# A change to a kernel

A Trainium2 kernel in raw Bass. Each change is traced through the code before it is run; then its result is given, and at the end why.

## The inputs

From the reference program:

~~~python
D_MODEL = 1024
BATCH = 1
SEQ = 256
DEPTH = 1
CHUNK = 64
Q_BLOCK = 128
A_HEADS = 8
A_HEAD_DIM = 64
A_WIDTH = A_HEADS * A_HEAD_DIM
IDX_HEADS = 8
IDX_DIM = 64
IDX_TOPK_MAX = 256
B_HEADS = 4
B_QK_DIM = 64
B_V_DIM = 128
B_QK_WIDTH = B_HEADS * B_QK_DIM
B_WIDTH = B_HEADS * B_V_DIM
MIX_WIDTH = A_WIDTH + B_WIDTH
IN_WIDTH = 3 * A_WIDTH + IDX_HEADS * IDX_DIM + IDX_DIM + IDX_HEADS + 2 * B_QK_WIDTH + 2 * B_WIDTH
REL_BUCKETS = 32
REL_MAX_DIST = 128
N_EXPERTS = 32
TOP_K = 4
D_FF = 1024
SWIGLU_LIMIT = 7.0
SWIGLU_ALPHA = 1.702
ROPE_BASE = 10000.0
RMS_EPS = 1e-5
LN_EPS = 1e-6
kernel_name = "hybrid_dsa_retention_moe_block"
_drawn_inputs = setup_inputs
def setup_inputs(seed: int = 0) -> dict:
    key = jax.random.key(seed)
    ks = jax.random.split(key, 16)
    f32 = jnp.float32
    def nrm(k, shape, scale):
        return jax.random.normal(k, shape, f32) * scale
    return {
        "x": nrm(ks[0], (BATCH, SEQ, D_MODEL), 1.0),
        "norm1_gain": 1.0 + nrm(ks[1], (DEPTH, D_MODEL), 0.02),
        "w_in": nrm(ks[2], (DEPTH, D_MODEL, IN_WIDTH), D_MODEL ** -0.5),
        "rel_bias": nrm(ks[3], (REL_BUCKETS, A_HEADS), 0.5),
        "idx_k_ln_gain": 1.0 + nrm(ks[4], (DEPTH, IDX_DIM), 0.02),
        "idx_k_ln_bias": nrm(ks[5], (DEPTH, IDX_DIM), 0.02),
        "ret_gn_gain": 1.0 + nrm(ks[6], (DEPTH, B_WIDTH), 0.02),
        "w_out": nrm(ks[7], (DEPTH, MIX_WIDTH, D_MODEL), MIX_WIDTH ** -0.5),
        "norm2_gain": 1.0 + nrm(ks[8], (DEPTH, D_MODEL), 0.02),
        "w_router": nrm(ks[9], (DEPTH, D_MODEL, N_EXPERTS), D_MODEL ** -0.5),
        "b_router": nrm(ks[10], (DEPTH, N_EXPERTS), 0.01),
        "w_mlp1": nrm(ks[11], (DEPTH, N_EXPERTS, D_MODEL, 2 * D_FF), D_MODEL ** -0.5),
        "b_mlp1": nrm(ks[12], (DEPTH, N_EXPERTS, 2 * D_FF), 0.01),
        "w_mlp2": nrm(ks[13], (DEPTH, N_EXPERTS, D_FF, D_MODEL), D_FF ** -0.5),
        "b_mlp2": nrm(ks[14], (DEPTH, N_EXPERTS, D_MODEL), 0.01),
        "final_gain": 1.0 + nrm(ks[15], (D_MODEL,), 0.02),
    }
def setup_inputs(seed=0):
    import zlib
    import numpy as np
    out = dict(_drawn_inputs(seed))
    spreads = {}
    factors = {'b_mlp1': 8.0, 'b_mlp2': 8.0, 'final_gain': 2.863}
    for name, (base, spread) in spreads.items():
        noise = np.random.default_rng([zlib.crc32(name.encode()), seed]).standard_normal(out[name].shape)
        drawn = base * np.exp(spread * noise) if base else spread * noise
        out[name] = jnp.asarray(drawn.astype(out[name].dtype))
    for name, factor in factors.items():
        out[name] = (out[name] * factor).astype(out[name].dtype)
    return out
~~~

## The kernel

This version passes the check below. Parts that the changes do not touch are left out, as marked.

~~~python
import numpy as np
import concourse.bass as bass
from concourse import mybir
from contextlib import ExitStack
F32 = mybir.dt.float32
BF16 = mybir.dt.bfloat16
I32 = mybir.dt.int32
ALU = mybir.AluOpType
ACT = mybir.ActivationFunctionType
AX = mybir.AxisListType
P = 128
D = 1024
S = 256
TT = S // P
# ... lines 15 to 19 left out
NE, TOPK, FF = 32, 4, 1024
SLOTS = 64
HALVES = 14
# ... lines 23 to 47 left out
    before = (np.arange(P)[:, None] < np.arange(P)[None, :]).astype(np.float32)
# ... lines 49 to 55 left out
def hybrid_block(nc, x, norm1_gain, w_in, rel_bias, idx_k_ln_gain, idx_k_ln_bias, ret_gn_gain, w_out,
# ... lines 57 to 59 left out
    with ctx:
# ... lines 61 to 64 left out
        w1r = sb("w1r", [P, 16, 2048])
# ... lines 66 to 79 left out
        st = sb("st", [P, 112])
# ... lines 81 to 83 left out
        def carve(region, at, shape):
            n = int(np.prod(shape))
            v = region[:, at:at + n]
# ... lines 87 to 92 left out
        low = w1r[:, 8:12, :].rearrange("p a b -> p (a b)")
        high = w1r[:, 12:16, :].rearrange("p a b -> p (a b)")
        win = [w1r[:, 2 * i:2 * i + 2, :].rearrange("p a (k n) -> p (a k) n", k=4) for i in range(4)]
# ... lines 96 to 134 left out
        before, ones = carve(arena, 3400, [P]), carve(arena, 3528, [P])
# ... lines 136 to 142 left out
        ysb = carve(arena, 3840, [2, 512])
        gT = carve(arena, 4864, [2, S])
        actT = carve(arena, 5376, [4, P])
        gT_last = carve(arena, 768, [2, S])
# ... lines 147 to 149 left out
        fgb = w1r[:, 8, 0:1024]
        res = w1r[:, 9:10, :].rearrange("p a (t d) -> p (a t) d", t=TT)
        ps = ctx.enter_context(nc.psum_tensor("ps", [P, 8, 512], F32))
# ... lines 153 to 184 left out
        w1_in = [sem(f"w1_in{i}") for i in range(8)]
        w2_in = [sem(f"w2_in{i}") for i in range(2)]
        w1_half = [sem(f"w1_half{i}") for i in range(4)]
        w1_early = sem("w1_early")
        w2_last = [sem(f"w2_last{i}") for i in range(6)]
        w1_used = sem("w1_used"); w2_used = sem("w2_used")
# ... lines 191 to 194 left out
        act_tr = sem("act_tr"); actT_sb = sem("actT_sb"); y_sb = sem("y_sb")
        gT_tr = sem("gT_tr"); gT_sb = sem("gT_sb"); scattered = sem("scattered"); added = [sem(f"added{t}") for t in range(TT)]
        shifted = sem("shifted")
        y_dve = sem("y_dve"); part_sum = sem("part_sum"); based = sem("based"); fin_sq = sem("fin_sq"); fin_inv = sem("fin_inv"); fin_root = sem("fin_root"); res_ready = sem("res_ready")
        last_dma = sem("last_dma")
# ... lines 200 to 202 left out
        w1_v = w_mlp1[0].rearrange("e (c p i a) f -> e c i p (a f)", c=2, p=P, i=2)
# ... lines 204 to 208 left out
        def _(sp):
# ... lines 210 to 213 left out
            def load_w1(e, i, pair):
                sp.dma_start(w1r[:, 2 * pair:2 * pair + 2, :].rearrange("p a f -> p (a f)"), w1_v[e, i // 2, i % 2]).then_inc(w1_in[pair], 16)
# ... lines 216 to 231 left out
            sp.dma_start(w1r[:, 6, :], w1_v[0, 1, 1, :, 0:2048]).then_inc(w1_in[3], 16)
            sp.dma_start(w1r[:, 7, :], w1_v[2, 1, 1, :, 2048:4096]).then_inc(w1_in[3], 16)
# ... lines 234 to 260 left out
            sp.dma_start(w1_extra, w1_v[0, 1, 1, :, 2048:4096]).then_inc(w1_in[3], 16)
            def next_half(base, e, par, h):
                sp.wait_ge(w1_used, 8 * base + (8 * (e - 2) + 4 * h + 4))
                at = 8 * par + 4 * h
                sp.dma_start(w1r[:, at:at + 4, :].rearrange("p a f -> p (a f)"), w1_c[e, h]).then_inc(w1_half[2 * par + h], 16)
            def next_w1(base, e, par, pairs=range(4)):
                for i in pairs:
                    sp.wait_ge(w1_used, 8 * base + (8 * (e - 2) + 2 * i + 2))
                    load_w1(e, i, 4 * par + i)
# ... lines 270 to 273 left out
            def last_w2(base):
                for e, at in ((NE - 2, 0), (NE - 1, 4)):
                    sp.wait_ge(w1_used, 8 * base + 8 * (NE - 2) + at + 2)
                    sp.dma_start(w1r[:, at:at + 2, :].rearrange("p a f -> p (a f)"), w2_v[e, 0]).then_inc(w2_last[at // 2], 16)
                    sp.wait_ge(w1_used, 8 * base + 8 * (NE - 2) + at + 4)
                    if at == 0:
                        sp.dma_start(w1r[:, 2:4, :].rearrange("p a f -> p (a f)"), w2_v[e, 1]).then_inc(w2_last[1], 16)
                    else:
                        sp.dma_start(w1r[:, 6, :], w2_v[e, 1, :, 0:2048]).then_inc(w2_last[3], 16)
                        sp.dma_start(w1r[:, 7, 0:1024], w2_v[e, 1, :, 2048:3072]).then_inc(w2_last[4], 16)
                        sp.dma_start(w1r[:, 7, 1024:2048], w2_v[e, 1, :, 3072:4096]).then_inc(w2_last[5], 16)
            def rest_of_sweep(base):
                def ahead(e, x, par):
                    next_w2(base, e)
                    next_half(base, x, par, 0)
                    next_half(base, x, par, 1)
                def between(e, x, par):
# ... lines 291 to 306 stand in the diff
                next_w2(base, 4)
                with sp.Fori(3, 6) as m:
                    between(2 * m - 1, 2 * m + 1, 1)
                    between(2 * m, 2 * m + 2, 0)
                with sp.Fori(6, NE // 2 - 1) as m:
                    ahead(2 * m - 1, 2 * m + 1, 1)
                    ahead(2 * m, 2 * m + 2, 0)
                next_w1(base, NE - 1, 1)
                next_w2(base, NE - 3)
                last_w2(base)
            rest_of_sweep(0)
            sp.wait_ge(sweeps_ready, 1)
            n = sp.value_load(n_sweeps[0:1, 0:1], min_val=1, max_val=SWEEPS)
            with sp.If(n > 1):
                with sp.Fori(1, n) as r:
                    base = sp.snap(r * NE)
                    sp.wait_ge(w2_used, 4 * base)
                    next_w1(base, 0, 0)
                    next_w2(base, 0)
                    next_w1(base, 1, 1)
                    rest_of_sweep(base)
# ... lines 328 to 339 stand in the diff
            def link(ins):
                chain[0] += 1
                ins.then_inc(pool_chain, 1)
                pool.wait_ge(pool_chain, chain[0])
            for half in (slice(0, 64), slice(64, 128)):
                pool.dma_start(ln_rows[0:1, half], idx_k_ln_gain).then_inc(ln_in, 16)
                pool.dma_start(ln_rows[1:2, half], idx_k_ln_bias).then_inc(ln_in, 16)
            pool.dma_start(onehot[0:32, :], c_onehot).then_inc(rel_in, 16)
            pool.dma_start(relb[0:32, :], rel_bias).then_inc(rel_in, 16)
            pool.dma_start(rot, c_rot.rearrange("p (a t n) -> p a t n", a=2, t=TT)).then_inc(rot_in, 16)
# ... lines 350 to 355 left out
            for dst, which in ((xcos, 0), (xsin, 1)):
                for tt in range(TT):
                    tab = rot[:, which, tt:tt + 1, :].to_broadcast((P, 16, 32))
                    link(nc.gpsimd.tensor_tensor(dst[:, tt, :].rearrange("p (g n) -> p g n", n=32), raw[:, tt], tab, ALU.mult))
# ... lines 360 to 376 left out
        def _(act):
# ... lines 378 to 496 left out
            def sigmoid(base, e):
                act.wait_ge(glu_ready, base + e + 1)
                if not (isinstance(e, int) and e == 0 and isinstance(base, int)):
# ... lines 500 to 504 left out
            def take_y(base, e, par):
                act.wait_ge(w2_used, 4 * base + 4 * (e + 1))
                lo = 64 * par
                nc.scalar.activation(ysb[lo:lo + 64, 0, :], ps[lo:lo + 64, 4, :], ACT.Copy)
                hi = 64 - lo
                nc.scalar.activation(ysb[hi:hi + 64, 1, :], ps[hi:hi + 64, 5, :], ACT.Copy).then_inc(y_sb, 1)
            def take_y_half(base, e, par, bank=4):
                act.wait_ge(w2_used, 4 * base + 4 * (e + 1))
                lo = 64 * par
                nc.scalar.activation(ysb[lo:lo + 64, 0, :], ps[lo:lo + 64, bank, :], ACT.Copy).then_inc(y_sb, 1)
# ... lines 515 to 517 left out
            def take_gT(half_base, m, to=gT):
                act.wait_ge(gT_tr, half_base + m + 1)
                nc.scalar.activation(to, ps[:, 6, :].rearrange("p (a n) -> p a n", a=2), ACT.Copy).then_inc(gT_sb, 1)
            def step(base, hb, m, par, first=False, last=False):
                e = 2 * m + par
                if not (first and par == 0):
                    sigmoid(base, e - 1)
                take_hg(base, e + 1)
                if not (first and par == 0):
# ... lines 527 to 529 left out
                if not (first and par == 0) and not last:
                    take_y(base, e - 1, 1 - par)
            def final(base, hb):
                sigmoid(base, NE - 2)
                take_act(base, NE - 2, actT_30)
                take_gT(hb, NE // 2 - 1, gT_last)
# ... lines 536 to 541 left out
            def sweep(base, hb, start=False):
                if not start:
                    take_hg(base, 0)
                step(base, hb, 0, 0, first=True)
                if start:
                    take_gateT()
                step(base, hb, 0, 1, first=True)
                with act.Fori(1, NE // 2 - 1) as m:
                    step(base, hb, m, 0)
                    step(base, hb, m, 1)
                step(base, hb, NE // 2 - 1, 0, last=True)
                final(base, hb)
            sweep(0, 0, start=True)
            act.wait_ge(sweeps_ready, 1)
            n = act.value_load(n_sweeps[0:1, 0:1], min_val=1, max_val=SWEEPS)
            with act.If(n > 1):
                with act.Fori(1, n) as r:
                    sweep(act.snap(r * NE), act.snap(r * (NE // 2)))
# ... lines 560 to 575 stand in the diff
            v = nc.vector
            chain = [0]
            def link(ins):
                chain[0] += 1
                ins.then_inc(dve_chain, 1)
                dve.wait_ge(dve_chain, chain[0])
            v.memset(spare[:, 1:2], 1.0).then_inc(one_ready, 1)
            v.memset(zeros, 0.0).then_inc(zeros_ready, 1)
            v.memset(spare[:, 2:3], RMS_EPS).then_inc(eps_ready, 1)
            v.memset(ones_early, 1.0)
# ... lines 586 to 588 left out
            for g in range(4):
                t, k = g // 2, 4 * (g % 2)
                dve.wait_ge(xt_done, g + 1)
                v.tensor_tensor(hT[:, k:k + 4, P * t:P * t + P], ps[:, 4 + g, :].rearrange("p (k n) -> p k n", k=4),
                                cols[:, k:k + 4].rearrange("p (k a) -> p k a", a=1).to_broadcast((P, 4, P)),
                                ALU.mult).then_inc(hT_ready, 1)
# ... lines 595 to 597 left out
            link(v.tensor_scalar(st[:, 96:98], st[:, 6:8], -1.0, None, ALU.mult))
            link(v.tensor_scalar(st[:, 98:100], st[:, 6:8], DH ** -0.5, None, ALU.mult))
            for t in range(TT):
                ins = v.tensor_scalar(diag[:, t, :], ident, st[:, 6 + t:7 + t], None, ALU.mult)
# ... lines 602 to 611 left out
            for t in range(TT):
                v.tensor_scalar(kin[:, t, :].rearrange("p (a n) -> p a n", a=2),
                                kiw[:, t, 0:64].rearrange("p (a n) -> p a n", a=1).to_broadcast((P, 2, 64)),
                                mv[:, t, 0:1], st[:, 30 + t:31 + t], ALU.subtract, ALU.mult).then_inc(kin_ready, 1)
            for t in range(TT):
                link(v.tensor_scalar(kiw[:, t, 64:72], kiw[:, t, 64:72], st[:, 6 + t:7 + t], IDX_SCALE, ALU.mult, ALU.mult))
# ... lines 618 to 622 left out
            v.tensor_scalar(kiT, ps[:, 4, 0:S], cols[:, LNG:LNG + 1], cols[:, LNB:LNB + 1], ALU.mult, ALU.add).then_inc(kiT_sb, 1)
            for h in range(AH):
                dve.wait_ge(idx_relu, h // 2 + 1)
                hot = relu[:, (h // 2) % 2, h % 2, :]
                for t, (a, b) in enumerate(((0, P), (P, KW))):
                    w = kiw[:, t, 64 + h:65 + h]
                    if h == 0:
                        ins = v.tensor_scalar(score[:, a:b], hot[:, a:b], w, None, ALU.mult)
                    else:
                        ins = v.scalar_tensor_tensor(score[:, a:b], hot[:, a:b], w, score[:, a:b], ALU.mult, ALU.add)
# ... lines 633 to 648 left out
            v.tensor_scalar(left[:, 0:P], left[:, 0:P], -3.2e38, MASKED, ALU.is_gt, ALU.mult).then_inc(mask_ready, 1)
            v.tensor_scalar(left[:, P:KW], left[:, P:KW], -3.2e38, MASKED, ALU.is_gt, ALU.mult).then_inc(mask_ready, 1)
# ... lines 651 to 656 left out
            for e in range(2):
                ins = v.tensor_scalar(sel_z[:, e, :], pick[0:96, e:e + 1].to_broadcast((96, SLOTS)), 1.0, None, ALU.mult)
            ins.then_inc(late_consts, 1)
            for t in range(TT):
# ... lines 661 to 663 left out
                v.scalar_tensor_tensor(gb[:, t, :], ps[:, t, :], st[:, 6 + t:7 + t], gb[:, t, :], ALU.mult, ALU.mult).then_inc(g_silu, 1)
            dve.wait_ge(dec_in, 16)
            for h in range(BH):
                dve.wait_ge(ret_s, h // 2 + 1)
                v.tensor_tensor(sT[:, h, :], ps[:, 4 + h, 0:KW], dec[:, h, :], ALU.mult).then_inc(sT_sb, 1)
# ... lines 669 to 680 left out
            for t in range(TT):
                for h in range(BH):
                    j = 4 * t + h
                    ins = v.tensor_scalar(yb[:, t, BV * h:BV * h + BV], ps[:, 4 + t, BV * h:BV * h + BV], gm[:, j, 0:1],
                                          st[:, 80 + j:81 + j], ALU.subtract, ALU.mult)
                link(ins)
                v.tensor_tensor(yb[:, t, :], yb[:, t, :], gb[:, t, :], ALU.mult).then_inc(yb_ready, 1)
            dve.wait_ge(proj_done, 7)
            dve.wait_ge(row_sb, 1)
            for b in range(2):
                v.tensor_tensor(kaT[:, 2 * b:2 * b + 2, :], ps[:, b, :].rearrange("p (g n) -> p g n", g=2),
                                rstd_row.rearrange("p (a n) -> p a n", a=1).to_broadcast((P, 2, S)), ALU.mult).then_inc(ka_sb, 1)
            for b in range(2):
                dve.wait_ge(ob_tr, b + 1)
                v.tensor_tensor(mixT[:, 4 + 2 * b:6 + 2 * b, :], ps[:, 6 + b, :].rearrange("p (k n) -> p k n", k=2),
                                cols[:, GN + 2 * b:GN + 2 * b + 2].rearrange("p (k a) -> p k a", a=1).to_broadcast((P, 2, S)),
                                ALU.mult).then_inc(mixB_sb, 1)
            for h in range(AH):
                dve.wait_ge(log_mm, h // 2 + 1)
                dve.wait_ge(L_ready, h // 2 + 1)
                v.scalar_tensor_tensor(L[:, h, 0:P], ps[:, 4 + h % 4, 0:P], st[:, 98:99], L[:, h, 0:P], ALU.mult, ALU.add)
                v.scalar_tensor_tensor(L[:, h, P:KW], ps[:, 4 + h % 4, P:KW], st[:, 99:100], L[:, h, P:KW], ALU.mult, ALU.add).then_inc(log_sb, 1)
# ... lines 703 to 705 left out
                v.tensor_scalar(st[:, 16 + 2 * h:18 + 2 * h], st[:, 16 + 2 * h:18 + 2 * h], -1.0, None, ALU.mult).then_inc(nmax_ready, 1)
            for h in range(AH):
                dve.wait_ge(exp_done, h + 1)
                link(v.reciprocal(st[:, 48 + 2 * h:50 + 2 * h], st[:, 32 + 2 * h:34 + 2 * h]))
                v.tensor_scalar(L[:, h, 0:P], L[:, h, 0:P], st[:, 48 + 2 * h:49 + 2 * h], None, ALU.mult)
                v.tensor_scalar(L[:, h, P:KW], L[:, h, P:KW], st[:, 49 + 2 * h:50 + 2 * h], None, ALU.mult).then_inc(p_norm, 1)
# ... lines 712 to 726 left out
            def half2(t):
                dve.wait_ge(squared, 3 + 2 * t)
                v.tensor_scalar(st[:, 104 + t:105 + t], st[:, 100 + 2 * t:101 + 2 * t], 1.0 / D, RMS_EPS, ALU.mult, ALU.add).then_inc(first_half, 1)
# ... lines 730 to 735 left out
            def choose(t):
                dve.wait_ge(route_mm, t + 1)
                dve.wait_ge(norm2_ready, t + 1)
                link(v.scalar_tensor_tensor(lg[:, t, 0:NE], ps[:, 6 - 3 * t, 0:NE], st[:, 6 + t:7 + t], br[:, :], ALU.mult, ALU.add))
# ... lines 740 to 743 left out
                v.tensor_scalar(st[:, 8 + t:9 + t], top8[:, t, 0:1], -1.0, None, ALU.mult).then_inc(top_ready, 1)
            def place(t, mm_done, count):
                dve.wait_ge(mm_done, count)
                link(v.scalar_tensor_tensor(rank[:, t, :], ps[:, 6, 64 + NE * t:64 + NE * t + NE], FAR, chosen[:, t, :], ALU.add, ALU.mult))
                v.tensor_scalar(onehotP[:, 0, t, :], slotn, rank[:, t, 0:1], st[:, 6 + t:7 + t],
                                ALU.is_equal, ALU.mult).then_inc(first_pick, 1)
            dve.wait_ge(wr_in, 16)
            v.tensor_tensor(wr, wr, cols[:, G2:G2 + KD].rearrange("p (k a) -> p k a", a=1).to_broadcast((P, KD, NE)),
                            ALU.mult).then_inc(wr_ready, 1)
# ... lines 753 to 770 left out
            def gates():
                for t in range(TT):
                    dve.wait_ge(ex_done, t + 1)
                    link(v.reciprocal(st[:, 20 + t:21 + t], st[:, 10 + t:11 + t]))
                    v.scalar_tensor_tensor(gate[:, t, :], ex[:, t, :], st[:, 20 + t:21 + t], chosen[:, t, :], ALU.mult, ALU.mult).then_inc(gates_ready, 1)
# ... lines 776 to 783 left out
            def one_hot(base, e, par, free=True):
                if free:
                    dve.wait_ge(hg_tr, base + e - 1)
                    dve.wait_ge(w1_used, 8 * base + 8 * (e - 1))
                if not (isinstance(e, int) and e == 1 and isinstance(base, int)):
                    v.tensor_scalar(sel_z[:, par, :], pick[0:96, bass.ds(e, 1)].to_broadcast((96, SLOTS)), 1.0, None, ALU.mult)
                for t in range(TT):
                    ins = v.tensor_scalar(onehotP[:, par, t, :], slotn, rank[:, t, bass.ds(e, 1)], st[:, 6 + t:7 + t],
                                          ALU.is_equal, ALU.mult)
                ins.then_inc(p_ready, 1)
            def take_hgT(base, e, par):
                dve.wait_ge(hg_tr, base + e + 1)
                v.tensor_tensor(hgT[:, par].rearrange("p j (c n) -> p (j c) n", c=2), ps[:, 7, :].rearrange("p (b n) -> p b n", b=8),
                                cols[:, GQ:GQ + 8].rearrange("p (b a) -> p b a", a=1).to_broadcast((P, 8, SLOTS)),
                                ALU.mult).then_inc(hgT_sb, 1)
            def take_first_hgT():
                for i in range(2):
                    dve.wait_ge((first_made, hg_tr)[i], 2 - i)
                    ins = v.tensor_tensor(hgT[:, 0, 2 * i:2 * i + 2].rearrange("p j (c n) -> p (j c) n", c=2),
                                          ps[:, 7 - i, 256 * i:256 * i + 256].rearrange("p (b n) -> p b n", b=4),
                                          cols[:, GQ + 4 * i:GQ + 4 * i + 4].rearrange("p (b a) -> p b a", a=1).to_broadcast((P, 4, SLOTS)),
                                          ALU.mult)
                    ins.then_inc((hgT_part, hgT_sb)[i], 1)
            def gated_one_hot(base, hb, e, m, par, free=True):
                if par == 0 and free:
                    dve.wait_ge(gT_tr, hb + m)
                for t in range(TT):
                    for which in range(2):
                        at = 64 * (par ^ which)
                        ins = v.tensor_scalar(gated[:, t, which, at:at + 64], slotn, rank[:, t, bass.ds(e, 1)],
                                              gate[:, t, bass.ds(e, 1)], ALU.is_equal, ALU.mult)
                ins.then_inc(gated_ready, 1)
            def swiglu(base, e, zb, free=True, lin=lin):
                z = ps[:, zb:zb + 2, :].rearrange("p b n -> p (b n)").rearrange("p (q j a) -> p q j a", j=4, a=2)
                dve.wait_ge(w1_used, 8 * base + 8 * (e + 1))
                g3, l3 = (w.rearrange("p (j q) -> p q j", j=4) for w in (glu, lin))
                if free:
# ... lines 821 to 824 left out
                v.scalar_tensor_tensor(lin, lin, 1.0, glu, ALU.add, ALU.mult).then_inc(prod_ready, 1)
                dve.wait_ge(prod_ready, base + e + 1)
                dve.wait_ge(sig_ready, base + e + 1)
                v.tensor_tensor(lin, lin, sig, ALU.mult).then_inc(act_ready, 1)
# ... lines 829 to 835 left out
            def step(base, hb, m, par, first=False):
                e = 2 * m + par
                one_hot(base, e + 1, 1 - par, free=not (first and par == 0))
                if not (first and par == 0):
                    swiglu(base, e - 1, 2 * (1 - par), free=not (first and par == 1))
                if par == 1 and not first:
                    add_back(hb, m - 1, 0)
                take_hgT(base, e + 1, 1 - par)
                if par == 1 and not first:
                    add_back(hb, m - 1, 1)
                if par == 1:
                    gated_one_hot(base, hb, e + 1, m + 1, 0)
                else:
                    gated_one_hot(base, hb, e + 1, m, 1)
            def take_y_half(base, e, par, bank=4):
                dve.wait_ge(w2_used, 4 * base + 4 * (e + 1))
# ... lines 852 to 858 stand in the diff
                base_sum(rb, 0)
                swiglu(base, NE - 1, 2, free=False, lin=lin_last)
                take_y_half(base, NE - 3, 1)
                base_sum(rb, 1)
                take_y_half(base, NE - 2, 0)
                take_y_half(base, NE - 1, 1, bank=6)
            def restore(r):
                dve.wait_ge(scattered, r * NE)
                for t in range(TT):
                    v.tensor_copy(acc[:, t, :], ps[:, 2 * t:2 * t + 2, :].rearrange("p b n -> p (b n)")).then_inc(added[t], 2)
            def sweep(base, hb, rb, start=False):
                if start:
                    gates()
                    dve.wait_ge(late_consts, 1)
                else:
                    one_hot(base, 0, 0, free=False)
# ... lines 875 to 878 left out
                step(base, hb, 0, 0, first=True)
                if start:
                    count_sweeps()
                gated_one_hot(base, hb, 0, 0, 0, free=False)
                step(base, hb, 0, 1, first=True)
# ... lines 884 to 887 left out
                final(base, rb)
            sweep(0, 0, 0, start=True)
            dve.wait_ge(sweeps_ready, 1)
            n = dve.value_load(n_sweeps[0:1, 0:1], min_val=1, max_val=SWEEPS)
            with dve.If(n > 1):
                with dve.Fori(1, n) as r:
                    v.tensor_scalar(rank[:, :, :], rank[:, :, :], -float(SLOTS), None, ALU.add).then_inc(shifted, 1)
                    dve.wait_ge(shifted, r)
                    restore(r)
                    sweep(dve.snap(r * NE), dve.snap(r * (NE // 2)), r)
# ... lines 898 to 915 stand in the diff
            pe.wait_ge(zeros_ready, 1)
            for i in range(5):
                mm(ps[:, 0, 0:S], zeros[:, 0:P], zeros, start=True, stop=True)
            pe.wait_ge(small_in, 16)
            for t in range(TT):
                pe.wait_ge(x_in[t], 16)
                for g in range(2):
                    for k in range(4):
                        ins = nc.tensor.transpose(ps[:, 4 + 2 * t + g, P * k:P * k + P], acc[:, t, P * (4 * g + k):P * (4 * g + k) + P], ident)
# ... lines 925 to 928 left out
            def one_tile(w, bank, n, t):
                for k in range(KD):
                    ins = mm(ps[:, bank + t, 0:n], hT[:, k, P * t:P * t + P], w[:, k, 0:n], start=(k == 0), stop=(k == KD - 1))
# ... lines 932 to 936 left out
            def by_head(w, bank):
                for g in range(4):
                    for k in range(KD):
                        ins = mm(ps[:, bank + g // 2, S * (g % 2):S * (g % 2) + S], w[:, k, P * g:P * g + P], hT[:, k, :],
# ... lines 941 to 953 left out
            mm(ps[0:AH, 5, 0:REL], relb[0:32, :], onehot[0:32, :], start=True, stop=True)
# ... lines 955 to 961 left out
            halves = (slice(0, 64), slice(64, 128))
            def index_scores(j):
# ... lines 964 to 971 left out
                for i, rows in enumerate(halves):
                    mm(ps[:, b + i, 0:P], qiT[rows, j, 0:P], kiT[rows, 0:P], start=True, stop=True)
                for i, rows in enumerate(halves):
                    ins = mm(ps[:, b + i, P:KW], qiT[rows, j, P:S], kiT[rows, :], start=True, stop=True)
# ... lines 976 to 978 left out
            for t in range(TT):
                for k in range(KD):
                    ins = mm(ps[:, t, :], hT[:, k, P * t:P * t + P], win[C_QKB][:, k, :], start=(k == 0), stop=(k == KD - 1))
# ... lines 982 to 987 left out
            for which in range(2):
                for g in range(2):
                    for t in range(TT):
                        at = 256 * which + 128 * g
                        ins = nc.tensor.transpose(ps[:, 4 + which, S * g + P * t:S * g + P * t + P], qkb[:, t, at:at + 128], ident)
                ins.then_inc(qkbT_tr, 1)
            pe.wait_ge(diag_ready, 1)
            mm(ps[:, 6, 0:S], ones_early, diag.rearrange("p t n -> p (t n)"), start=True, stop=True).then_inc(row_mm, 1)
# ... lines 996 to 999 left out
            for g in range(2):
                for i, rows in enumerate(halves):
                    mm(ps[:, 4 + 2 * g + i, 0:S], kbT[rows, g, 0:P], qbT[rows, g, :], start=True, stop=True)
                for i, rows in enumerate(halves):
                    ins = mm(ps[:, 4 + 2 * g + i, S:KW], kbT[rows, g, P:S], qbT[rows, g, P:S], start=True, stop=True)
# ... lines 1005 to 1008 left out
            for h in range(BH):
                ins = mm(ps[:, 4, BV * h:BV * h + BV], sT[:, h, 0:P], vb[:, 0, BV * h:BV * h + BV], start=True, stop=True)
            ins.then_inc(ret_y, 1)
            for h in range(BH):
                mm(ps[:, 5, BV * h:BV * h + BV], sT[:, h, P:S], vb[:, 0, BV * h:BV * h + BV], start=True, stop=False)
                ins = mm(ps[:, 5, BV * h:BV * h + BV], sT[:, h, S:KW], vb[:, 1, BV * h:BV * h + BV], start=False, stop=True)
# ... lines 1015 to 1023 left out
            def logits(j):
# ... lines 1025 to 1031 left out
                for i, rows in enumerate(halves):
                    mm(ps[:, b + i, 0:P], qaT[rows, j, 0:P], kaT[rows, j, 0:P], start=True, stop=True)
                for i, rows in enumerate(halves):
                    ins = mm(ps[:, b + i, P:KW], qaT[rows, j, P:S], kaT[rows, j, :], start=True, stop=True)
# ... lines 1036 to 1039 left out
            for t in range(TT):
                for k in range(KD):
                    ins = mm(ps[:, 2 + t, :], hT[:, k, P * t:P * t + P], win[C_VA % 4][:, k, :], start=(k == 0), stop=(k == KD - 1))
# ... lines 1043 to 1046 left out
            for t in range(TT):
                if t == 1:
                    pe.wait_ge(va_sb, 2)
                for c in range(2):
                    for k in range(4, 8):
                        ins = mm(ps[:, 2 * t + c, :], mixT[:, k, P * t:P * t + P], wout[:, k, 512 * c:512 * c + 512], start=(k == 4), stop=False)
            ins.then_inc(half_mm, 1)
            def values(g):
# ... lines 1055 to 1058 left out
                for i, rows in enumerate(halves):
                    h = 2 * g + i
                    mm(ps[rows, 6 + g % 2, 0:S], va[:, 0, DH * h:DH * h + DH], pT[:, h % 4, 0:S], start=True, stop=False)
                for i, rows in enumerate(halves):
                    h = 2 * g + i
                    ins = mm(ps[rows, 6 + g % 2, P:S], va[:, 1, DH * h:DH * h + DH], pT[:, h % 4, S:KW], start=False, stop=True)
# ... lines 1065 to 1078 left out
            def project(t, c, ks=range(4)):
                for k in ks:
                    ins = mm(ps[:, 2 * t + c, :], mixT[:, k, P * t:P * t + P], wout[:, k, 512 * c:512 * c + 512], start=False, stop=(k == 3))
# ... lines 1082 to 1090 left out
            def route(t):
                for k in range(KD):
# ... lines 1093 to 1096 left out
                    ins = mm(ps[:, 6 - 3 * t, 0:NE], x2T[:, k, P * t:P * t + P], wr[:, k, :], start=(k == 0), stop=(k == KD - 1))
                ins.then_inc(route_mm, 1)
            def gather_first(t):
# ... lines 1100 to 1102 left out
                for c in range(2):
                    ins = mm(ps[64 * c:64 * c + 64, 4, :], onehotP[:, 0, t, :],
# ... lines 1105 to 1107 left out
            def z_bias(base, e, par, free=True):
                if free:
                    pe.wait_ge(z_read, base + e - 1)
                for n in range(2):
                    for c in range(2):
                        at = 1024 * c + 512 * n
                        mm(ps[64 * c:64 * c + 64, 2 * par + n, :], sel_z[:, par, :], bias3[:, at:at + 512], start=True, stop=False)
# ... lines 1115 to 1126 left out
            mm(ps[:, 6, 64:64 + NE], before, chosen[:, 0, :], start=True, stop=True).then_inc(rank_mm, 1)
            x2_T(1, 1)
            route(1)
            mm(ps[:, 6, 64 + NE:64 + 2 * NE], ones, chosen[:, 0, :], start=True, stop=False)
            gather_first(0)
            pe.wait_ge(chosen_ready, 2)
            mm(ps[:, 6, 64 + NE:64 + 2 * NE], before, chosen[:, 1, :], start=False, stop=True).then_inc(rank_mm, 1)
            pe.wait_ge(bias_part, 3)
            pe.wait_ge(late_consts, 2)
            z_bias(0, 0, 0, free=False)
            gather_first(1).then_inc(first_made, 1)
            mm(ps[:, 5, 0:NE], ones, chosen[:, 0, :], start=True, stop=False)
            mm(ps[:, 5, 0:NE], ones, chosen[:, 1, :], start=False, stop=True).then_inc(count_mm, 1)
# ... lines 1140 to 1144 left out
            def gather(base, e, par):
                pe.wait_ge(p_ready, base + e)
                for t in range(TT):
                    for c in range(2):
                        ins = mm(ps[64 * c:64 * c + 64, 6, :], onehotP[:, par, t, :],
                                 h2[:, t, :].rearrange("p (j c q) -> p c j q", j=4, c=2)[:, c],
                                 start=(t == 0), stop=(t == TT - 1))
                ins.then_inc(gathered, 1)
            def gather_T(base, e):
                pe.wait_ge(hg_sb, base + e)
                for j in range(4):
                    ins = nc.tensor.transpose(ps[:, 7, P * j:P * j + P], hg[:, P * j:P * j + P], ident)
                ins.then_inc(hg_tr, 1)
            def z_rows(base, lap, k, par, halves, early=None, row=None):
                if halves and k % 4 == 0:
                    pe.wait_ge(w1_half[2 * par + k // 4], 16 * lap)
                if not halves and k % 2 == 0:
                    pe.wait_ge(w1_in[4 * par + k // 2], 16 * lap + (32 if par == 0 and k == 6 else 0))
                if early is not None:
                    pe.wait_ge(w1_early, 16 * early)
                for n in range(2):
                    for c in range(2):
                        at = 1024 * c + 512 * n
                        ins = mm(ps[64 * c:64 * c + 64, 2 * par + n, :], hgT[:, par, k % 4, 64 * (k // 4):64 * (k // 4) + 64],
                                 (w1r[:, 8 * par + k, :] if row is None else row)[:, at:at + 512], start=False, stop=(k == 7))
                ins.then_inc(w1_used, 1)
# ... lines 1171 to 1176 left out
            def hgT_until(e):
                return min(e + 3, NE) if isinstance(e, int) else e + 3
            def down(base, wb, e, par, free=True, ks=range(8)):
                pe.wait_ge(actT_sb, base + e + 1)
                if free:
                    pe.wait_ge(y_sb, base + e)
                for k in ks:
                    if k % 4 == 0:
                        pe.wait_ge(w2_in[k // 4], 16 * wb + 16 * (e + 1))
                    for c in range(2):
                        at = 64 * (par ^ c)
                        col = 1024 * (k % 2) + 512 * c
                        ins = mm(ps[at:at + 64, 4 + c, :], actT[:, k % 4, 64 * (k // 4):64 * (k // 4) + 64],
# ... lines 1190 to 1192 left out
            def down_late(par, row, act, ks, landed, hb, bank=4):
                for k in ks:
                    if k in landed:
                        pe.wait_ge(w2_last[landed[k]], hb + 16)
                    for c in range(2):
                        at = 64 * (par ^ c)
                        col = 1024 * (k % 2) + 512 * c
                        ins = mm(ps[at:at + 64, bank + c, :], act[:, k % 4, 64 * (k // 4):64 * (k // 4) + 64],
                                 w1r[:, row + k // 2, col:col + 512], start=(k == 0), stop=(k == 7))
                    if k % 2 == 1:
                        ins.then_inc(w2_used, 1)
            def gate_T():
                pe.wait_ge(gates_ready, TT)
                for i in range(4):
                    ins = mm(ps[32 * i:32 * i + 32, 4, 0:P], gate[:, i // 2, :], ident, start=True, stop=True)
                ins.then_inc(first_made, 1)
            def scatter(base, hb, j, t):
                if t == 0:
                    pe.wait_ge(y_sb, base + 2 * j + 2)
# ... lines 1212 to 1214 left out
                with_bias = isinstance(base, int) and isinstance(j, int) and j == 0
                if with_bias:
                    pe.wait_ge(b2_in, 64)
                    pe.wait_ge(first_copied, 3)
                    for c in range(2):
                        at = 64 * t + 32 * c
                        mm(ps[:, 4 + c, :], gateT[at:at + 32, :], b2f[at:at + 32, :], start=True, stop=False)
                for c in range(2):
                    ins = mm(ps[:, 4 + c, :], gT[:, c, P * t:P * t + P], ysb[:, c, :], start=not with_bias, stop=True)
                ins.then_inc(scattered, 1)
            def open_sum(t):
                for c in range(2):
                    ins = mm(ps[:, 2 * t + c, :], bias3[:, 0:P], bias3[:, 0:512], start=True, stop=False)
                ins.then_inc(part_sum, 1)
            def add_pair(t, gates, stop=False):
# ... lines 1230 to 1235 stand in the diff
                for which in range(2):
                    for t in range(TT):
                        ins = nc.tensor.transpose(ps[:, 6, S * which + P * t:S * which + P * t + P], gated[:, t, which, :], ident)
                ins.then_inc(gT_tr, 1)
            def step(base, hb, wb, rb, m, par, first=False, last=False):
                e = 2 * m + par
                halves = not (isinstance(m, int) and m < 2)
                if halves:
                    lap = rb * (HALVES - par) + m - 1
                else:
                    lap = rb * (2 + par) + m + 1
                head = first and par == 0
# ... lines 1248 to 1257 stand in the diff
                if not head:
                    gather(base, e + 1, 1 - par)
                if head and isinstance(base, int):
                    pe.wait_ge(hgT_sb, base + e + 1)
                z_rows(base, lap, 2, par, halves)
# ... lines 1263 to 1275 stand in the diff
                if not head:
                    act_T(base, e - 1)
# ... lines 1278 to 1284 stand in the diff
                    if first and isinstance(base, int):
                        pe.wait_ge(first_copied, 3)
                    down(base, wb, e - 1, 1 - par, free=not (first and par == 1))
            def final(base, hb, wb, rb):
                e, lap = NE - 1, rb * 3 + 3
                pe.wait_ge(hgT_sb, base + e + 1)
                z_bias(base, e, 1)
                for k in range(4):
                    z_rows(base, lap, k, 1, False)
                pe.wait_ge(z_read, base + e)
                open_sum(0)
                for k in range(4, 6):
                    z_rows(base, lap, k, 1, False)
                act_T(base, e - 1)
# ... lines 1299 to 1323 stand in the diff
                    pe.wait_ge(added[0], hb)
                    pe.wait_ge(added[1], hb)
                    gather(base, 0, 0)
                    gather_T(base, 0)
                step(base, hb, wb, rb, 0, 0, first=True)
                if start:
                    gate_T()
                step(base, hb, wb, rb, 0, 1, first=True)
                step(base, hb, wb, rb, 1, 0)
                step(base, hb, wb, rb, 1, 1)
                with pe.Fori(2, NE // 2 - 1) as m:
                    step(base, hb, wb, rb, m, 0)
                    step(base, hb, wb, rb, m, 1)
                step(base, hb, wb, rb, NE // 2 - 1, 0, last=True)
                final(base, hb, wb, rb)
# ... lines 1339 to 1360 left out
~~~

## The check

Each version is built for the chip and then run in the instruction-level simulator with its race detector on. The run must end, and the outputs must be finite and agree with the reference within bounds. A version can fail by a data race, a semaphore race, a deadlock, NaN or inf, wrong values, a read of memory that it has not written, or a refusal by the build. The simulator fills memory that was never written with NaN and refuses most reads of bytes that still belong to an earlier tile.

## Change 1, to the kernel above

~~~diff
--- before.py
+++ after.py
@@ -291,16 +291,19 @@
                     next_half(base, x, par, 0)
                     next_w2(base, e)
                     next_half(base, x, par, 1)
-                for k in range(4):
-                    sp.wait_ge(w1_used, 8 * base + k + 1)
-                    sp.dma_start(w1r[:, k, :], w1_v[2, 0, k // 2, :, 2048 * (k % 2):2048 * (k % 2) + 2048]).then_inc((w1_early, w1_in[k // 2])[k % 2], 16)
+                def by_row(e, par, rows):
+                    for k in rows:
+                        pair = 4 * par + k // 2
+                        sp.wait_ge(w1_used, 8 * base + 8 * (e - 2) + k + 1)
+                        sp.dma_start(w1r[:, 8 * par + k, :], w1_v[e, k // 4, k // 2 % 2, :, 2048 * (k % 2):2048 * (k % 2) + 2048]).then_inc((w1_early, w1_in[pair])[k % 2], 16)
+                by_row(2, 0, range(6))
                 if isinstance(base, int):
-                    next_w1(base, 2, 0, range(2, 3))
                     sp.wait_ge(w1_used, 7)
                     sp.dma_start(w1r[:, 6, :], w1_v[2, 1, 1, :, 0:2048]).then_inc(w1_in[3], 16)
                 else:
-                    next_w1(base, 2, 0, range(2, 4))
-                next_w1(base, 3, 1)
+                    next_w1(base, 2, 0, range(3, 4))
+                by_row(3, 1, range(2))
+                next_w1(base, 3, 1, range(1, 4))
                 ahead(1, 4, 0)
                 ahead(2, 5, 1)
                 ahead(3, 6, 0)
@@ -328,12 +331,13 @@
             sp.wait_ge(w1_used, n * (8 * NE))
             sp.dma_start(fgb, final_gain.rearrange("(a d) -> a d", a=1).to_broadcast((P, D))).then_inc(last_dma, 16)
             out_v = out[0].rearrange("(t p) d -> p t d", p=P)
-            for i, (t, c) in enumerate(((0, 0), (0, 1), (1, 0))):
-                sp.wait_ge(res_ready, i + 1)
-                sp.dma_start(out_v[:, t, 512 * c:512 * c + 512], res[:, t, 512 * c:512 * c + 512]).then_inc(last_dma, 16)
+            sp.wait_ge(res_ready, 1)
+            sp.dma_start(out_v[:, 0], res[:, 0, :]).then_inc(last_dma, 16)
+            sp.wait_ge(res_ready, 2)
+            sp.dma_start(out_v[:, 1, 0:512], res[:, 1, 0:512]).then_inc(last_dma, 16)
             sp.wait_ge(fin_root, 3)
             sp.dma_start(out_v[:, 1, 512:1024], res[:, 1, 512:1024]).then_inc(last_dma, 16)
-            sp.wait_ge(last_dma, 80)
+            sp.wait_ge(last_dma, 64)
         @block.gpsimd
         def _(pool):
             chain = [0]
@@ -560,16 +564,15 @@
             def root(t):
                 act.wait_ge(fin_sq, t + 1)
                 nc.scalar.activation(st[:, 4 + t:5 + t], st[:, t:t + 1], ACT.Sqrt, scale=1.0 / D, bias=spare[:, 2:3]).then_inc(fin_root, 1)
-            act.wait_ge(part_sum, 3 * n)
+            act.wait_ge(part_sum, 4 * n)
             nc.scalar.activation(arena[:, 2304:3328], ps[:, 0:2, :].rearrange("p b n -> p (b n)"), ACT.Square,
                                  accum_out=st[:, 0:1]).then_inc(fin_sq, 1)
             root(0)
             act.wait_ge(scattered, n * NE)
-            act.wait_ge(fin_inv, 1)
             nc.scalar.activation(arena[:, 2304:3328], ps[:, 2:4, :].rearrange("p b n -> p (b n)"), ACT.Square,
                                  accum_out=st[:, 1:2]).then_inc(fin_sq, 1)
             root(1)
-            act.wait_ge(fin_inv, 3)
+            act.wait_ge(fin_inv, 4)
             nc.scalar.activation(res[:, 1, 512:1024], res[:, 1, 512:1024], ACT.Copy, scale=st[:, 7:8]).then_inc(fin_root, 1)
         @block.vector
         def _(dve):
@@ -852,7 +855,7 @@
                 hi = 64 - 64 * par
                 v.tensor_copy(ysb[hi:hi + 64, 1, :], ps[hi:hi + 64, bank + 1, :]).then_inc(y_dve, 1)
             def base_sum(rb, t):
-                dve.wait_ge(part_sum, 3 * rb + t + 1)
+                dve.wait_ge(part_sum, 4 * rb + t + 1)
                 v.tensor_copy(ps[:, 2 * t:2 * t + 2, :].rearrange("p b n -> p (b n)"), acc[:, t, :]).then_inc(based, 1)
             def final(base, rb):
                 swiglu(base, NE - 2, 0)
@@ -898,18 +901,16 @@
             def inverse(t):
                 dve.wait_ge(fin_root, t + 1)
                 v.reciprocal(st[:, 6 + t:7 + t], st[:, 4 + t:5 + t]).then_inc(fin_inv, 1)
-                dve.wait_ge(fin_inv, t + 2)
-            def result(t, c):
-                v.scalar_tensor_tensor(res[:, t, 512 * c:512 * c + 512], ps[:, 2 * t + c, :], st[:, 6 + t:7 + t],
-                                       fgb[:, 512 * c:512 * c + 512], ALU.mult, ALU.mult).then_inc(res_ready, 1)
+                dve.wait_ge(fin_inv, t + 3)
             dve.wait_ge(last_dma, 16)
+            dve.wait_ge(part_sum, 4 * n)
+            v.tensor_tensor(res[:, 0, :], ps[:, 0:2, :].rearrange("p b n -> p (b n)"), fgb, ALU.mult).then_inc(fin_inv, 1)
             dve.wait_ge(scattered, n * NE)
             v.tensor_tensor(res[:, 1, 512:1024], ps[:, 3, :], fgb[:, 512:1024], ALU.mult).then_inc(fin_inv, 1)
             inverse(0)
-            result(0, 0)
-            result(0, 1)
+            v.tensor_scalar(res[:, 0, :], res[:, 0, :], st[:, 6:7], None, ALU.mult).then_inc(res_ready, 1)
             inverse(1)
-            result(1, 0)
+            v.scalar_tensor_tensor(res[:, 1, 0:512], ps[:, 2, :], st[:, 7:8], fgb[:, 0:512], ALU.mult, ALU.mult).then_inc(res_ready, 1)
         @block.tensor
         def _(pe):
             mm = nc.tensor.matmul
@@ -1230,6 +1231,11 @@
                 for c in range(2):
                     ins = mm(ps[:, 2 * t + c, :], gates[:, c, P * t:P * t + P], ysb[:, c, :], start=False, stop=stop)
                 return ins
+            def add_expert(t, par, gates, stop=False):
+                for c in range(2):
+                    at = 64 * (par ^ c)
+                    ins = mm(ps[:, 2 * t + c, :], gates[at:at + 64, c, P * t:P * t + P], ysb[at:at + 64, c, :], start=False, stop=stop)
+                return ins
             def gates_T(base, hb, j):
                 pe.wait_ge(gated_ready, base + 2 * j + 2)
                 pe.wait_ge(hg_sb, base + (NE - 1 if isinstance(j, int) and j == NE // 2 - 1 else 2 * j + 2))
@@ -1248,10 +1254,9 @@
                 if head and isinstance(base, int):
                     pe.wait_ge(hgT_part, 1)
                 else:
+                    z_bias(base, e, par, free=not first)
                     pe.wait_ge(hgT_sb, base + e + 1)
-                if not (first and par == 0 and isinstance(base, int)):
-                    z_bias(base, e, par, free=not first)
-                z_rows(base, lap, 0, par, halves, early=2 * rb + 2 if isinstance(m, int) and (m, par) == (1, 0) else None)
+                z_rows(base, lap, 0, par, halves, early=4 * rb + 4 if isinstance(m, int) and (m, par) == (1, 0) else None)
                 z_rows(base, lap, 1, par, halves)
                 if par == 0 and not first:
                     pe.wait_ge(gT_sb, hb + m)
@@ -1263,13 +1268,9 @@
                 if par == 1 and not first:
                     scatter(base, hb, m - 1, 0)
                 z_rows(base, lap, 3, par, halves)
-                if head:
-                    gather(base, e + 1, 1 - par)
-                else:
+                if not head:
                     gather_T(base, e + 1)
                 z_rows(base, lap, 4, par, halves)
-                if head:
-                    gather_T(base, e + 1)
                 if par == 1 and not first:
                     scatter(base, hb, m - 1, 1)
                 z_rows(base, lap, 5, par, halves)
@@ -1278,7 +1279,11 @@
                 z_rows(base, lap, 6, par, halves)
                 if par == 1:
                     gates_T(base, hb, m)
+                if head:
+                    gather(base, e + 1, 1 - par)
                 z_rows(base, lap, 7, par, halves, row=w1_extra if head and isinstance(base, int) else None)
+                if head:
+                    gather_T(base, e + 1)
                 if not head and not last:
                     if par == 1 and not first:
                         pe.wait_ge(added[1], hb + m)
@@ -1299,25 +1304,31 @@
                 gates_T(base, hb, NE // 2 - 1)
                 for k in range(6, 8):
                     z_rows(base, lap, k, 1, False)
+                pe.wait_ge(based, 2 * rb + 1)
+                pe.wait_ge(y_sb, base + e - 2)
+                add_expert(0, 0, gT)
                 down(base, wb, e - 2, 1, ks=range(4))
                 pe.wait_ge(z_read, base + e + 1)
                 open_sum(1)
                 down(base, wb, e - 2, 1, ks=range(4, 8))
                 pe.wait_ge(actT_sb, base + e)
                 act_T(base, e, lin_last)
-                pe.wait_ge(based, 2 * rb + 1)
                 pe.wait_ge(y_sb, base + e - 1)
                 pe.wait_ge(y_dve, 3 * rb + 1)
-                add_pair(0, gT)
+                add_expert(0, 1, gT)
                 pe.wait_ge(based, 2 * rb + 2)
                 add_pair(1, gT)
                 down_late(0, 0, actT_30, range(8), {0: 0, 4: 1}, hb)
                 pe.wait_ge(actT_sb, base + e + 1)
                 down_late(1, 4, actT_last, range(8), {0: 2, 4: 3, 6: 4, 7: 5}, hb, bank=6)
                 pe.wait_ge(gT_sb, hb + NE // 2)
+                pe.wait_ge(y_sb, base + e)
+                pe.wait_ge(y_dve, 3 * rb + 2)
+                add_expert(0, 0, gT_last).then_inc(part_sum, 1)
+                pe.wait_ge(part_sum, 4 * rb + 3)
                 pe.wait_ge(y_sb, base + e + 1)
                 pe.wait_ge(y_dve, 3 * rb + 3)
-                add_pair(0, gT_last, stop=True).then_inc(part_sum, 1)
+                add_expert(0, 1, gT_last, stop=True).then_inc(part_sum, 1)
                 add_pair(1, gT_last, stop=True).then_inc(scattered, 4)
             def sweep(base, hb, wb, rb, start=False):
                 if not start:
~~~

### Trace

1. The hunks, in order.
- SP sweep: `by_row` loads expert 2 rows 0..5 and expert 3 rows 8, 9 one row at a time; touches `w1r`, `w1_early`, `w1_in[0..2]`, `w1_in[4]`, `w1_used`.
- SP tail: three output DMAs instead of four; `res_ready` 1, 2; `last_dma` 64.
- ACT tail: `part_sum` 4n; the wait `fin_inv >= 1` before the second Square is removed; last wait `fin_inv` 4.
- DVE `base_sum`: `part_sum` 4rb+t+1.
- DVE tail: new `tensor_tensor` from `ps[:, 0:2, :]` into `res[:, 0, :]`; `fin_inv` t+3; `result` replaced.
- PE: new `add_expert`, K=64 matmuls into bank 2t+c.
- PE `step`: `z_bias` moved before the `hgT_sb` wait; `early` 4rb+4; head `gather` and `gather_T` moved later.
- PE `final`: two `add_pair(0, ...)` split into `add_expert` calls; one more `part_sum` increment.

2. `w1_early` and `w1_in`. In `by_row(2, 0, range(6))`, k = 0, 2, 4 raise `w1_early` and k = 1, 3, 5 raise `w1_in[0]`, `[1]`, `[2]`. In `by_row(3, 1, range(2))`, k = 0 (row 8) raises `w1_early` and k = 1 (row 9) raises `w1_in[4]`. That is 64 on `w1_early` per sweep, and each `w1_in` keeps one increment of 16 per load as before. Source index `w1_v[e, k // 4, k // 2 % 2]` for k = 4 is `[2, 1, 0]`, equal to `load_w1` with i = 2. The PE waits for `16 * (4 * rb + 4)` = 64 at expert 2, row 0: the full count, so rows 0, 2, 4 and 8 have landed. Can it deadlock? The row 8 load waits `w1_used >= 8 * 1 + 0 + 1` = 9, met at expert 1's k = 0, which the PE issues before expert 2. Its write over row 8 follows that same read. In sweep 1 the wait is 128 with base 32, again the full count. The count closes.

3. `last_dma`: `fgb` 16 plus three stores 48 gives 64, matching `sp.wait_ge(last_dma, 64)`. The DVE's `wait_ge(last_dma, 16)` passes before any store can issue, since stores need `res_ready`. `res_ready` now has two increments, matching waits 1 and 2.

4. `part_sum` per sweep on the PE: `open_sum(0)` 1, `open_sum(1)` 2, `add_expert(0, 0, gT_last)` 3, `add_expert(0, 1, gT_last, stop=True)` 4. `base_sum` waits 4rb+1 and 4rb+2: right for rb = 0 (1, 2) and rb = 1 (5, 6). The PE's own wait 4rb+3 is met by its previous matmul.

5. `fin_inv` on the DVE: 1 after the new product, 2 after the bank 3 product, 3 and 4 after the reciprocals. `inverse(0)` waits 3, which covers the write of `res[:, 0, :]` before the in-place `tensor_scalar`. ACT's `fin_inv >= 4` covers `st[:, 7:8]` and `res[:, 1, 512:1024]`. No cycle: `fin_root` 1 and 2 need only `part_sum`, `scattered`, `fin_sq`.

6. `add_expert` row tiles. For par 0, c = 0 takes rows 0:64 into bank 2t and c = 1 rows 64:128 into bank 2t+1; par 1 swaps them. So a par 0 call followed by a par 1 call writes one bank from two row tiles. The Trainium skill (PSUM — Partial Sum Buffer) says such writes need software ordering. The `gT_last` pair is closed by `pe.wait_ge(part_sum, 4 * rb + 3)`. For the `gT` pair the later waits `actT_sb`, `y_sb`, `y_dve` depend on matmuls issued after the first call (`down` via `w2_used`), and matmuls complete in program order, so that pair is ordered too.

7. Early `add_expert(0, 0, gT)` in `final`, e = 31. It waits `y_sb >= base + 29`, the `take_y` of expert 28 (expert j gives j+1). That copy writes `ysb[0:64, 0]` and `ysb[64:128, 1]`, the exact slices read. Is `gT` for pair 14 present? `step(m=15, par=0)` has `pe.wait_ge(gT_sb, hb + m)` = 15, reached by `take_gT` for m = 14. Is `based >= 1` reachable? `base_sum(rb, 0)` needs `part_sum` 1 from `open_sum(0)`, already issued; the DVE lines before it in `final` beyond `swiglu(NE - 2)` are partly left out. Expert 30's overwrite of `ysb[0:64, 0]` waits `w2_used` 4·31, raised by `down_late`, later on the PE.

8. Head `gather` moved after row 6. It waits `p_ready >= base + 1`, from `one_hot(base, 1)`, issued without waits; `gather_T` waits `hg_sb`, whose ACT side is left out. In sweep 0, `gate_T` and step (0, 1) still follow, and the latter waits `hgT_sb >= 2`. `z_bias` for the first head of sweep 0 is skipped as before; in the `else` branch it now precedes the `hgT_sb` wait, and it reads `sel_z[:, par]`, written by `one_hot` and covered by the earlier `gather` wait on `p_ready`. No fault shows in the printed lines.

9. The tail, banks 0 and 1, n = 1. ACT: `act.wait_ge(part_sum, 4 * n)` then Square reading `ps[:, 0:2, :]` on all 128 partitions. DVE: `dve.wait_ge(last_dma, 16)`, `dve.wait_ge(part_sum, 4 * n)`, then `tensor_tensor` reading the same `ps[:, 0:2, :]`. Does anything order the two reads? ACT's Square waits on nothing from the DVE; the DVE product waits on neither `fin_sq` nor `fin_root`. Both are released by the same increment, `part_sum` = 4. In the old code the DVE read banks 0 and 1 only in `result(0, c)`, after `fin_root >= 1`, which followed the Square. That order is gone.

10. The tail, bank 3. ACT waits `scattered >= 32` and reads `ps[:, 2:4, :]`; the DVE waits `scattered >= 32` and reads `ps[:, 3, :]`. The removed `act.wait_ge(fin_inv, 1)` was the line that placed ACT's read after the DVE's. No remaining wait replaces it: `root(0)` waits only `fin_sq`. The bank 2 read in the last `scalar_tensor_tensor` stays ordered by `fin_root >= 2`.

11. Are two reads a conflict? The Trainium skill (PSUM — Partial Sum Buffer) states that a ScalarE read with a VectorE read on one bank and quadrant raises `PSUM_COLLISION`, reads against reads included, with wrong data for the colliding readers. Steps 9 and 10 each give such a pair, unordered on every schedule and started by one shared increment.

12. Weighing. Counts on `w1_early`, `last_dma`, `part_sum`, `fin_inv` and `res_ready` agree, no cycle appears, and the arithmetic of the tail is unchanged (product by `fgb`, then by the inverse root). The fault is the pair of unordered ACT and DVE accesses to banks 0 and 1, then bank 3. Should the detector track only write conflicts, the run would end with right values; the passing code's explicit wait on `fin_inv` before that read, and the skill's rule, point to a reported bank conflict. The forecast is a data race in PSUM, first at banks 0 and 1.

Verdict before the run: it fails with a data race (chance of passing: 22 in 100).

### Result

The version failed with a data race.

~~~text
PsumBankConflict: PSUM bank conflict (core 0): Activation READ(ps) and the earlier DVE READ(ps) both use PSUM bank 0, partitions 0-31, and nothing orders them: the earlier instruction is DVE instruction #681 and engine Activation is only synchronized with DVE instructions through #680.
Prior Instruction I-2165 : DVE TensorTensor wait:S[part_sum]>=R[DVE_tmp_2162] out=[dt.float32@w1r_set+18432:[[32768, 128], [1, 1024]]] in=[dt.float32@ps_set:[[4096, 128], [1, 1024]], dt.float32@w1r_set+16384:[[32768, 128], [1, 1024]]] op=AluOpType.mult  update:S[fin_inv]++1
Current Instruction I-1200 : ACT Activation wait:S[part_sum]>=R[Activation_tmp_1196] out=[dt.float32@arena_set+2304:[[5888, 128], [1, 1024]], dt.float32@st_set:[[112, 128], [1, 1]]] in=[dt.float32@ps_set:[[4096, 128], [1, 1024]], 0, 1, 0] func=ActivationFunctionType.Square  update:S[fin_sq]++1
~~~

## Trying a fix

Steps 9 and 10 found it: the bank 0 message pairs ACT's first Square (I-1200) with the DVE product #681 (I-2165), both released by `part_sum`. The repair must order that pair one way and also restore an order for bank 3, where `fin_inv >= 1` was removed.

~~~diff
--- before.py
+++ after.py
@@ -570,4 +570,5 @@
             root(0)
             act.wait_ge(scattered, n * NE)
+            act.wait_ge(fin_inv, 2)
             nc.scalar.activation(arena[:, 2304:3328], ps[:, 2:4, :].rearrange("p b n -> p (b n)"), ACT.Square,
                                  accum_out=st[:, 1:2]).then_inc(fin_sq, 1)
@@ -905,4 +906,5 @@
             dve.wait_ge(last_dma, 16)
             dve.wait_ge(part_sum, 4 * n)
+            dve.wait_ge(fin_sq, 1)
             v.tensor_tensor(res[:, 0, :], ps[:, 0:2, :].rearrange("p b n -> p (b n)"), fgb, ALU.mult).then_inc(fin_inv, 1)
             dve.wait_ge(scattered, n * NE)
~~~

The order becomes ACT Square of banks 0 and 1, DVE product of them, DVE product of bank 3, ACT Square of banks 2 and 3. `fin_inv` 2 is the bank 3 product, which needs only `fin_sq` 1, `scattered` and `last_dma`, so no cycle forms, and no count changes. The remaining risk is a fault hidden earlier in the changed sweep, in the moved `gather` or the half-row matmuls; the traced counts there agree. Chance of passing: 88 in 100.

The patched version passed the check.

The run shows that the two waits together satisfy the check with every count unchanged; the version was not run on a chip. The patch cures both pairs, bank 3 as well as banks 0 and 1, and no run tested the bank 3 wait alone. It gives up the overlap of the two engines' reads and keeps the early product. The forecast's "needs only `fin_sq` 1, `scattered` and `last_dma`" is short: `dve.wait_ge(part_sum, 4 * n)` precedes that product too.

## Why change 1 failed

By the Trainium skill (PSUM — Partial Sum Buffer), two engines may not use one bank and quadrant at once, reads against reads included. Before the change, `result(0, c)` came after `inverse(0)` waited for `fin_root >= 1`, and `act.wait_ge(fin_inv, 1)` guarded bank 3.

A run on the chip could go wrong too: by that page, overlapping reads raise `PSUM_COLLISION` (status 1004) and mostly return wrong data.

The trace in hindsight. Steps 9, 10 and 11 decided it. The result settles step 12's doubt: unordered reads are reported.

Step 12 says that "the arithmetic of the tail is unchanged". For `res[:, 0, :]` the order of the two products is swapped: `result(0, c)` multiplied by the inverse root first and by `fgb` second, and the new code multiplies by `fgb` first. This can change only the rounding, and the patched version passed with it. The bank 2 product still multiplies by the inverse root first.

Step 6 says `actT_sb` depends "on matmuls issued after the first call". The wait for 31 concerns expert 30, whose `act_T(base, e - 1)` precedes `add_expert(0, 0, gT)`; the printed lines that order the pair are the waits `y_sb >= base + e - 1` and `y_dve >= 3 * rb + 1`.

Step 8 says `sel_z[:, par]` is "written by `one_hot`". For expert 1 of the first sweep `one_hot` skips that write; the loop that raises `late_consts` makes it.

Step 7 says the VectorE lines before `base_sum(rb, 0)` in `final` are "partly left out". The printed lines are complete there: `base_sum(rb, 0)` directly follows `swiglu(base, NE - 2, 0)`, and only lines inside `swiglu` are left out.

Steps 6, 7 and 8 rested on left-out lines: `w2_used` in `down`, the `take_gT` call, expert 30's ScalarE copy, and `hg_sb`. The patched version passed, so no fault showed there.

To carry over. When a change moves a VectorE or ScalarE PSUM access or drops a wait, list each other engine's access to the same bank and quadrant and find the semaphore chain between the two. A shared wait on the producing matmul does not order two readers.
